# A change to a kernel

A Trainium2 kernel in raw Bass. Each change is traced through the code before it is run; then its result is given, and at the end why.

## The inputs

From the reference program:

~~~python
D_MODEL = 1024
BATCH = 1
SEQ = 256
DEPTH = 2
CHUNK = 64
N_MIXERS = 2
N_ATTN_LAYERS = (DEPTH + 1) // 2
N_HGRN_LAYERS = DEPTH // 2
A_HEADS = 8
A_HEAD_DIM = D_MODEL // (2 * A_HEADS)
A_QK_WIDTH = A_HEADS * 2 * A_HEAD_DIM
A_V_WIDTH = A_HEADS * 2 * A_HEAD_DIM
Q_BLOCK = 128
ROT_DIM = A_HEAD_DIM // 4
ROPE_THETA = 500000.0
H_EXPAND = 128
H_HEADS = D_MODEL // H_EXPAND
H_WIDTH = H_HEADS * H_EXPAND
H_VDIM = H_WIDTH // H_HEADS
N_EXPERTS = 64
N_GROUPS = 8
TOPK_GROUP = 4
TOP_K = 8
EXPERT_FF = D_MODEL // 4
ROUTED_SCALE = 2.5
MOE_BLOCK = 256
ALPHA = (2 * DEPTH) ** 0.25
BETA = (8 * DEPTH) ** -0.25
LN_EPS = 1e-5
kernel_name = "hybrid_diffattn_hgrn2_moe_deepnorm"
_drawn_inputs = setup_inputs
def setup_inputs(seed: int = 0) -> dict:
    key = jax.random.key(seed)
    ks = jax.random.split(key, 24)
    def nrm(k, shape, scale):
        return jax.random.normal(k, shape, jnp.float32) * scale
    x = nrm(ks[0], (BATCH, SEQ, D_MODEL), 1.0)
    attn_w_in = jnp.concatenate([
        nrm(ks[1], (N_ATTN_LAYERS, D_MODEL, 2 * A_QK_WIDTH), D_MODEL ** -0.5),
        nrm(ks[2], (N_ATTN_LAYERS, D_MODEL, A_V_WIDTH), BETA * D_MODEL ** -0.5)], axis=-1)
    attn_w_out = nrm(ks[3], (N_ATTN_LAYERS, A_V_WIDTH, D_MODEL), BETA * A_V_WIDTH ** -0.5)
    attn_lambda = nrm(ks[4], (N_ATTN_LAYERS, 4, A_HEAD_DIM), 0.1)
    attn_subln = 1.0 + nrm(ks[5], (N_ATTN_LAYERS, 2 * A_HEAD_DIM), 0.02)
    hgrn_w_in = jnp.concatenate([
        nrm(ks[6], (N_HGRN_LAYERS, D_MODEL, 2 * H_WIDTH), D_MODEL ** -0.5),
        nrm(ks[7], (N_HGRN_LAYERS, D_MODEL, H_WIDTH), BETA * D_MODEL ** -0.5),
        nrm(ks[8], (N_HGRN_LAYERS, D_MODEL, H_WIDTH), D_MODEL ** -0.5)], axis=-1)
    hgrn_w_out = nrm(ks[9], (N_HGRN_LAYERS, H_WIDTH, D_MODEL), BETA * H_WIDTH ** -0.5)
    hgrn_lower_bounds = nrm(ks[10], (DEPTH, H_WIDTH), 0.1)
    hgrn_norm = 1.0 + nrm(ks[11], (N_HGRN_LAYERS, H_VDIM), 0.02)
    moe_router = nrm(ks[12], (DEPTH, D_MODEL, N_EXPERTS), D_MODEL ** -0.5)
    moe_router_bias = nrm(ks[13], (DEPTH, N_EXPERTS), 0.01)
    moe_w_gate_up = nrm(ks[14], (DEPTH, N_EXPERTS, D_MODEL, 2 * EXPERT_FF), D_MODEL ** -0.5)
    moe_w_down = nrm(ks[15], (DEPTH, N_EXPERTS, EXPERT_FF, D_MODEL), BETA * EXPERT_FF ** -0.5)
    shared_w_gate_up = nrm(ks[16], (DEPTH, D_MODEL, 2 * EXPERT_FF), D_MODEL ** -0.5)
    shared_w_down = nrm(ks[17], (DEPTH, EXPERT_FF, D_MODEL), BETA * EXPERT_FF ** -0.5)
    ln_gain = 1.0 + nrm(ks[18], (DEPTH, 2, D_MODEL), 0.02)
    ln_bias = nrm(ks[19], (DEPTH, 2, D_MODEL), 0.02)
    return {"x": x, "attn_w_in": attn_w_in, "attn_w_out": attn_w_out, "attn_lambda": attn_lambda,
            "attn_subln": attn_subln, "hgrn_w_in": hgrn_w_in, "hgrn_w_out": hgrn_w_out,
            "hgrn_lower_bounds": hgrn_lower_bounds, "hgrn_norm": hgrn_norm, "moe_router": moe_router,
            "moe_router_bias": moe_router_bias, "moe_w_gate_up": moe_w_gate_up, "moe_w_down": moe_w_down,
            "shared_w_gate_up": shared_w_gate_up, "shared_w_down": shared_w_down,
            "ln_gain": ln_gain, "ln_bias": ln_bias}
def setup_inputs(seed=0):
    import zlib
    import numpy as np
    out = dict(_drawn_inputs(seed))
    spreads = {}
    factors = {'hgrn_lower_bounds': 5.786, 'hgrn_norm': 3.801}
    for name, (base, spread) in spreads.items():
        noise = np.random.default_rng([zlib.crc32(name.encode()), seed]).standard_normal(out[name].shape)
        drawn = base * np.exp(spread * noise) if base else spread * noise
        out[name] = jnp.asarray(drawn.astype(out[name].dtype))
    for name, factor in factors.items():
        out[name] = (out[name] * factor).astype(out[name].dtype)
    return out
~~~

## The kernel

This version passes the check below. Parts that the changes do not touch are left out, as marked.

~~~python
import math
from contextlib import ExitStack
import numpy as np
import concourse.bass as bass
from concourse import mybir
ALU = mybir.AluOpType
ACT = mybir.ActivationFunctionType
AX = mybir.AxisListType.X
F32 = mybir.dt.float32
F32R = mybir.dt.float32r
I32 = mybir.dt.int32
P = 128
SEQ, D = 256, 1024
TT = SEQ // P
J = D // P
DEPTH = 2
CHUNK = 64
BANK = 512
HALVES = D // BANK
# ... lines 20 to 26 left out
FF = D // 4
FT = FF // P
SLOTS = 64
PAIRS = NE // 2
RESIDUAL_AT = 8
SHARED_AT = 20
# ... lines 33 to 82 left out
ITEMS = []
# ... lines 84 to 97 left out
def build_trunk(nc, x_in, attn_w_in, attn_w_out, attn_lambda, attn_subln, hgrn_w_in, hgrn_w_out,
# ... lines 99 to 105 left out
    with ctx:
# ... lines 107 to 119 left out
        y_hi = sb("y_hi", [P, HALVES, BANK], F32R)
        y_lo = sb("y_lo", [P, HALVES, BANK], F32R)
# ... lines 122 to 126 left out
        ps = ctx.enter_context(nc.psum_tensor("ps", [P, 8, BANK], F32))
# ... lines 128 to 132 left out
        def gate_up_of(slot):
# ... lines 134 to 146 left out
        mask_r, ident_r = y_hi[:, 0, 0:P + SEQ], y_hi[:, 1, 0:P]
# ... lines 148 to 158 left out
        xg = part(work, 0, 2, J, P)
        sh_hidT = part(work, 5632, FT * SEQ)
        silu, hid, hidT = part(work, 2048, 2, FF), part(work, 2560, 2, FF), part(work, 3072, 2, FT, P)
# ... lines 162 to 172 left out
        gate_slot = part(small, 66, 2)
        ovf_cols = small[:, 68:70]
        stats = part(small, 203, TT, HALVES, 6)
# ... lines 176 to 219 left out
        ovf_cols_ok, ovf_row_ps, ovf_ok = sem("ovf_cols_ok"), sem("ovf_row_ps"), sem("ovf_ok")
        sh_ps, sh_silu, sh_hid, shT_ps, shT_ev = sem("sh_ps"), sem("sh_silu"), sem("sh_hid"), sem("shT_ps"), sem("shT_ev")
        pick_ok, xg_ps, xg_ev, gu_ps = sem("pick_ok"), sem("xg_ps"), sem("xg_ev"), sem("gu_ps")
        silu_ok, hid_ok, hidT_ps, hidT_ev = sem("silu_ok"), sem("hid_ok"), sem("hidT_ps"), sem("hidT_ev")
        dn_ps, yhi_ok, ylo_ok, moe_ps = sem("dn_ps"), sem("yhi_ok"), sem("ylo_ok"), sem("moe_ps")
        sdn_ps = sem("sdn_ps")
        mask_ok, alpha_ok, gates_ok = sem("mask_ok"), sem("alpha_ok"), sem("gates_ok")
        scores_clear, sq_ok = sem("scores_clear"), sem("sq_ok")
        dve_chain, act_chain = sem("dve_chain"), sem("act_chain")
        OV = [{n: sem(f"o{layer}_{n}") for n in ("gu_in", "dn_in", "pick", "xps", "xev", "gups", "silu", "hid", "tps", "tev", "dps", "yhi", "ylo", "done")}
# ... lines 230 to 233 left out
        def expert_gu(layer, e):
            w = moe_w_gate_up[layer]
            w = w[e] if isinstance(e, int) else w[bass.ds(e, 1)].rearrange("a d n -> (a d) n")
            return w.rearrange("(p j) n -> p (j n)", j=J)
        def expert_dn(layer, e):
            w = moe_w_down[layer]
            w = w[e] if isinstance(e, int) else w[bass.ds(e, 1)].rearrange("a d n -> (a d) n")
            return w.rearrange("(p j) n -> p (j n)", j=FT)
        def last_use(k):
            name, layer, c = ITEMS[k]
            return {"in": (proj_ps, 12 * layer + 2 * c + 2), "out": (outp_ps, 4 * layer + 2 * c + 2),
                    "ln": (x_ready, 4 * layer + 2 * c + 2), "sgu": (sh_ps, TT * (layer + 1)), "sdn": (sdn_ps, layer + 1)}[name]
        @block.sync
        def _(sp):
            def load_item(k):
                name, layer, c = ITEMS[k]
# ... lines 250 to 255 left out
                elif name == "out":
# ... lines 257 to 259 left out
                elif name == "ln":
                    for i, v in enumerate((ln_gain, ln_bias)):
                        sp.dma_start(buf[:, i * D:(i + 1) * D], v[layer, c:c + 1, :].broadcast_to([P, D])).then_inc(stream_in[k % 2], 16)
                    return
                elif name == "sgu":
                    dst, src = buf, shared_w_gate_up[layer].rearrange("(p j) n -> p (j n)", j=J)
                else:
                    dst, src = buf[:, 0:DN], shared_w_down[layer].rearrange("(p j) n -> p (j n)", j=FT)
# ... lines 268 to 278 stand in the diff
            def load_last_pair(layer):
                g, e = layer * PAIRS + PAIRS - 1, NE - 2
                sp.wait_ge(gu_ps, g - 1)
                for part_, arrived in enumerate((gu_in[2:4], tail_gu_in)):
                    cols = slice(part_ * GU // 2, (part_ + 1) * GU // 2)
                    for i in range(2):
                        sp.dma_start(gate_up_of(2 + i)[:, cols], expert_gu(layer, e + i)[:, cols]).then_inc(arrived[i], 16)
                sp.wait_ge(dn_ps, 2 * g - 2)
                for half, arrived in enumerate((dn_in[2:4], tail_dn_in)):
                    cols = slice(half * BANK, (half + 1) * BANK)
                    for i in range(2):
                        dst, src = (v.rearrange("p (f n) -> p f n", f=FT)[:, :, cols] for v in (down_of(2 + i), expert_dn(layer, e + i)))
# ... lines 291 to 308 left out
            for layer in range(DEPTH):
# ... lines 310 to 312 left out
                sp.dma_start(w_router[:], rows(moe_router[layer])).then_inc(router_in, 16)
                sp.dma_start(bias_row[:], moe_router_bias[layer:layer + 1, :].broadcast_to([P, NE])).then_inc(bias_in, 16)
                prefetch_at = ITEM["out", 0, 0] if layer == 0 else k
                while ITEMS[k] != ("ln", layer, 1):
                    if k == prefetch_at:
                        load_pair(layer, 0, 0, 0, down_parts=(0, 1)[:2 - layer])
                    load_item(k)
                    k += 1
# ... lines 321 to 327 stand in the diff
                        sp.wait_ge(outp_ps, 4 * (layer + 1))
                        load_pair(layer, 1, 2, 1, parts=(1,), down_parts=())
# ... lines 330 to 337 stand in the diff
                        load_pair(layer, it * 2 + u, it * 4 + 2 * u, u)
                load_pair(layer, PAIRS - 2, NE - 4, 0)
                load_last_pair(layer)
                load_item(k)
                k += 1
                s = OV[layer]
                sp.wait_ge(ovf_ok, layer + 1)
                n = sp.value_load(ovf_list[0:1, 0:1], min_val=0, max_val=OVF - 1)
                with sp.If(n > 0):
                    sp.wait_ge(dn_ps, 2 * PAIRS * (layer + 1))
                    with sp.Fori(0, n) as i:
                        e = sp.value_load(ovf_list[0:1, bass.ds(i + 1, 1)], min_val=0, max_val=NE - 1)
                        sp.wait_ge(s["done"], i + 1)
                        sp.dma_start(gate_up_of(0), expert_gu(layer, e)).then_inc(s["gu_in"], 16)
# ... lines 352 to 362 left out
        def _(pe):
            def item(name, layer, c):
                k = ITEM[name, layer, c]
                n = sum(2 if ITEMS[i][0] == "ln" else 1 for i in range(k % 2, k + 1, 2))
# ... lines 367 to 398 left out
            def turn_heads(o, tt, hh, bank):
                for i in range(4):
                    h = 4 * hh + i
                    t = pe.transpose(ps[:, bank, i * P:(i + 1) * P], o[:, tt, h * P:(h + 1) * P], ident)
                t.then_inc(oT_ps, 1)
            def out_unit(layer, c, tt, heads):
                w = item("out", layer, c).rearrange("p (h n) -> p h n", h=HEADS)
                for h in heads:
                    t = pe.matmul(ps[:, tt * HALVES + c, :], oT[:, h, tt * P:(tt + 1) * P], w[:, h, :],
# ... lines 408 to 421 left out
            def turn(r):
# ... lines 423 to 474 left out
            turn(0)
            turn(1)
            unit(4)
            turn(2)
            turn(3)
# ... lines 480 to 488 left out
            turn(4)
            turn(5)
# ... lines 491 to 493 left out
            turn(6)
            turn(7)
# ... lines 496 to 522 left out
            for c in range(HALVES):
# ... lines 524 to 526 left out
            def gather(g, r, bank=4):
                if r == 0:
                    pe.wait_ge(pick_ok, g + 2)
                if bank == 4:
                    pe.wait_ge(xg_ev, 3 * g + r)
                for i in range(2):
                    j = 2 * r + i
                    for n, (tt, half) in enumerate([(tt, half) for tt in range(TT) for half in (x_hi, x_lo)]):
                        t = pe.matmul(ps[:, bank, i * 2 * P:(i + 1) * 2 * P].rearrange("p (u c) -> p u c", u=2),
                                      half[:, tt, j, :], pick[:, :, tt, :], start=(n == 0), stop=(n == 3))
                t.then_inc(xg_ps, 1)
            def turn_pick(g, u, gates, bank=4):
                if not isinstance(g, int) or g % PAIRS:
                    pe.wait_ge(xg_ev, 3 * g + (4, 2)[u])
                for tt in range(TT):
                    pe.transpose(ps[:, bank, tt * P:(tt + 1) * P], pick[:, u, tt, :].bitcast(F32), ident)
                for tt in range(TT):
# ... lines 544 to 550 stand in the diff
                    pe.wait_ge(gu_in[2 * u + i], turn)
                for j in range(J):
                    if last and j == J // 2:
                        for i in range(2):
                            pe.wait_ge(tail_gu_in[i], 16 * (g // PAIRS + 1))
                    if rounds and j % 2 == 0:
# ... lines 557 to 563 stand in the diff
            def turn_hidden(g, u, layer, first):
                pe.wait_ge(hid_ok, g + 1)
                if first:
                    pe.wait_ge(shT_ev, TT * layer + 1)
                for f in range(FT):
                    t = pe.transpose(ps[:, 6, f * P:(f + 1) * P], hid[:, u, f:FF:FT], ident)
                t.then_inc(hidT_ps, 1)
            def down(g, u, half, turn, last=False):
                if half == 0:
                    pe.wait_ge(hidT_ev, g + 1)
                    for i in range(2):
                        pe.wait_ge(dn_in[2 * u + i], turn)
                elif last:
                    for i in range(2):
                        pe.wait_ge(tail_dn_in[i], 16 * (g // PAIRS + 1))
                for f in range(FT):
                    for i in range(2):
                        a, b = i * SLOTS, (i + 1) * SLOTS
                        at = f * D + half * BANK
                        t = pe.matmul(ps[a:b, 5 + 2 * half, :], hidT[:, u, f, a:b],
                                      down_of(2 * u + i)[:, at:at + BANK], start=(f == 0), stop=(f == FT - 1))
                t.then_inc(dn_ps, 1)
            def scatter(g, u, half, first=False, last=False):
                pe.wait_ge(ylo_ok, 2 * g + half + 1)
                if half == 0:
                    pe.wait_ge(xg_ev, 3 * g + (5, 3)[u])
                for tt in range(TT):
                    for y in (y_hi, y_lo):
                        pe.matmul(ps[:, tt * HALVES + half, :], place[:, u, tt * P:(tt + 1) * P], y[:, half, :],
                                  start=first and y is y_hi, stop=last and y is y_lo, skip_group_check=True)
            def experts(layer):
# ... lines 595 to 620 left out
                base = layer * PAIRS
                def turn_shared(tt):
                    pe.wait_ge(sh_hid, TT * layer + tt + 1)
                    if tt:
                        pe.wait_ge(hidT_ev, base + SHARED_AT)
                    for f in range(FT):
                        t = pe.transpose(ps[:, 6, BANK // 2 + f * P:BANK // 2 + (f + 1) * P], hid[:, 1, f:FF:FT], ident)
                    t.then_inc(shT_ps, 1)
                def turn_list():
                    pe.wait_ge(ovf_cols_ok, layer + 1)
                    for i in range(2):
                        a = P + NE + i * OVF
                        t = pe.matmul(ps[0:1, 0, a:a + OVF], ovf_cols[:, i:i + 1], ident[:, 0:OVF], start=True, stop=True)
                    t.then_inc(ovf_row_ps, 1)
                def shared_down():
                    pe.wait_ge(shT_ev, TT * (layer + 1))
                    w = item("sdn", layer, 0)
                    for tt in range(TT):
                        for half in range(HALVES):
                            for f in range(FT):
                                t = pe.matmul(ps[:, tt * HALVES + half, :], sh_hidT[:, f * SEQ + tt * P:f * SEQ + (tt + 1) * P],
# ... lines 642 to 644 left out
                def residual():
                    pe.wait_ge(alpha_ok, 2)
                    for tt in range(TT):
                        for half in range(HALVES):
                            for a in (alpha_hi, alpha_lo):
                                for part_ in (x_hi, x_lo):
                                    pe.matmul(ps[:, tt * HALVES + half, :].rearrange("t (p j) -> t p j", j=J), a[:],
                                              part_[:, tt, :, 64 * half:64 * (half + 1)].rearrange("t j p -> t p j"),
# ... lines 653 to 682 stand in the diff
                        turn_pick(g + 1, 1, gates(e + 2))
                    down(g, u, 0, turn)
                    if ahead:
                        gather(g + 1, 2)
# ... lines 687 to 694 stand in the diff
                    with pe.Fori(a, b) as it:
                        for u in range(2):
                            step(it * 2 + u, it * 4 + 2 * u, u, it * 16 + (first_turn + 16))
                first_turn = 16 * (PAIRS // 2) * layer
# ... lines 699 to 706 stand in the diff
                shared_gate_up(1)
                turn_shared(1)
                shared_down()
                steps(SHARED_AT // 2, PAIRS // 2 - 1)
                for p in range(PAIRS - 2, PAIRS):
                    step(p, 2 * p, p % 2, first_turn + 16 * (p // 2 + 1), last=(p == PAIRS - 1))
                scatter(base + PAIRS - 1, 1, 1, last=True)
                s = OV[layer]
                n = pe.value_load(ovf_list[0:1, 0:1], min_val=0, max_val=OVF - 1)
                with pe.If(n > 0):
                    pe.drain().then_inc(s["done"], 1)
                    with pe.Fori(0, n) as i:
# ... lines 719 to 737 left out
                        for j in range(J):
                            t = pe.matmul(ps[:, 5, :], xg[:, 0, j, :], gate_up_of(0)[:, j * BANK:(j + 1) * BANK],
                                          start=(j == 0), stop=(j == J - 1))
                        t.then_inc(s["gups"], 1)
                        pe.wait_ge(s["hid"], i + 1)
                        for f in range(FT):
                            t = pe.transpose(ps[:, 6, f * P:(f + 1) * P], hid[:, 0, f:FF:FT], ident)
# ... lines 745 to 747 left out
                        for half in range(HALVES):
                            for f in range(FT):
                                at = f * D + half * BANK
                                t = pe.matmul(ps[:, 5 + 2 * half, :], hidT[:, 0, f, :], down_of(0)[:, at:at + BANK],
                                              start=(f == 0), stop=(f == FT - 1))
                        t.then_inc(s["dps"], 1)
                        pe.wait_ge(s["ylo"], i + 1)
                        for half in range(HALVES):
                            for tt in range(TT):
                                for y in (y_hi, y_lo):
                                    pe.matmul(ps[:, tt * HALVES + half, :], place[:, 0, tt * P:(tt + 1) * P], y[:, half, :],
                                              start=False, stop=(y is y_lo), skip_group_check=True)
# ... lines 760 to 774 left out
            def level(i):
# ... lines 776 to 779 left out
                bank = level_bank(i)
# ... lines 781 to 788 left out
                elif m == 64:
# ... lines 790 to 794 left out
                else:
                    for h in range(HEADS):
                        for tt in range(TT):
                            for q in range(4):
# ... lines 799 to 803 left out
                                t = pe.matmul(ps[32 * q:32 * q + 32, bank, 32 * k:32 * k + 32], lhs, rhs,
# ... lines 805 to 843 left out
        def _(act):
# ... lines 845 to 849 left out
            def f(out_, in_, func=ACT.Copy, **kw):
                return nc.scalar.activation(out_, in_, func, **kw)
# ... lines 852 to 856 left out
            def out_copy(n, tt, hh, bank, gain):
                act.wait_ge(oT_ps, n + 1)
                f(oT[:, 4 * hh:4 * hh + 4, tt * P:(tt + 1) * P], ps[:, bank, :].rearrange("p (h t) -> p h t", h=4),
# ... lines 860 to 894 left out
            def weights(h):
# ... lines 896 to 919 left out
            for h in range(3):
                project(5 + h)
                weights(h)
# ... lines 923 to 928 left out
            weights(3)
# ... lines 930 to 935 left out
            weights(4)
# ... lines 937 to 939 left out
            weights(5)
# ... lines 941 to 944 left out
            weights(6)
            head_out(6)
            weights(7)
# ... lines 948 to 952 left out
            def experts(layer):
                act.wait_ge(logit_ps, layer + 1)
                f(score, ps[:, 4, 0:P].rearrange("p (a e) -> p a e", a=TT), ACT.Sigmoid).then_inc(score_ok, 1)
                base = layer * PAIRS
                def shared_silu(tt):
                    act.wait_ge(sh_ps, TT * layer + tt + 1)
                    f(silu[:, 1, :], ps[:, 5, 0:FF], ACT.Silu).then_inc(sh_silu, 1)
                def shared_turned(tt):
                    act.wait_ge(shT_ps, TT * layer + tt + 1)
                    f(sh_hidT.rearrange("p (f a c) -> p f a c", f=FT, a=TT)[:, :, tt, :],
                      ps[:, 6, BANK // 2:BANK].rearrange("p (f c) -> p f c", f=FT)).then_inc(shT_ev, 1)
                def gathered(g, r, bank=4):
                    act.wait_ge(xg_ps, 3 * g + r + 1)
                    f(xg[:, :, 2 * r:2 * r + 2, :].rearrange("p u j c -> p j u c"),
                      ps[:, bank, :].rearrange("p (j u c) -> p j u c", j=2, u=2)).then_inc(xg_ev, 1)
                def placed(g, u, bank=4):
                    act.wait_ge(xg_ps, 3 * g + (5, 3)[u])
# ... lines 970 to 994 stand in the diff
                        placed(g + 1, 0)
                def steps(a, b):
                    with act.Fori(a, b) as it:
                        for u in range(2):
                            step(it * 2 + u, u)
# ... lines 1000 to 1007 stand in the diff
                steps(SHARED_AT // 2, PAIRS // 2 - 1)
                step(PAIRS - 2, 0)
                step(PAIRS - 1, 1, last=True)
                s = OV[layer]
                act.wait_ge(ovf_ok, layer + 1)
                n = act.value_load(ovf_list[0:1, 0:1], min_val=0, max_val=OVF - 1)
                with act.If(n > 0):
                    act.wait_ge(s["done"], 1)
                    act.drain().then_inc(s["xev"], 1)
                    with act.Fori(0, n) as i:
                        for r in range(2):
                            act.wait_ge(s["xps"], i * 3 + (r + 1))
                            f(xg[:, 0, 4 * r:4 * r + 4, :], ps[:, 4, :].rearrange("p (j c) -> p j c", j=4)).then_inc(s["xev"], 1)
                        act.wait_ge(s["xps"], i * 3 + 3)
                        f(place[:, 0, :], ps[:, 4, 0:SEQ])
                        f(gate_slot[:, 0:1], ps[:, 4, SEQ:SEQ + 1]).then_inc(s["xev"], 1)
                        act.wait_ge(s["gups"], i + 1)
                        f(silu[:, 0, :], ps[:, 5, 0:FF], ACT.Silu).then_inc(s["silu"], 1)
                        act.wait_ge(s["tps"], i + 1)
                        f(hidT[:, 0, :, :], ps[:, 6, 0:SEQ].rearrange("p (f c) -> p f c", f=FT)).then_inc(s["tev"], 1)
                        act.wait_ge(s["dps"], i + 1)
                        for half in range(HALVES):
                            t = f(y_hi[:, half, :], ps[:, 5 + 2 * half, :])
# ... lines 1031 to 1035 left out
            def project_rows(n):
# ... lines 1037 to 1039 left out
                f(dst, ps[:, n % 4, :], ACT.Copy if n < 24 else ACT.Silu).then_inc(proj_ev, 1)
# ... lines 1041 to 1049 left out
            def exponentials(i):
# ... lines 1051 to 1057 left out
                elif m == 64:
# ... lines 1059 to 1063 left out
            def pieces(i):
# ... lines 1065 to 1068 left out
                elif i == 1:
# ... lines 1070 to 1077 left out
            for i in range(4):
                act.wait_ge(proj_ps, n + 1)
                f(h_qT[:, 2 * i:2 * i + 2, :], ps[:, n % 4, :].rearrange("p (h t) -> p h t", h=2), ACT.Silu).then_inc(proj_ev, 1)
# ... lines 1081 to 1115 left out
        def _(dve):
# ... lines 1117 to 1123 left out
            stt = nc.vector.scalar_tensor_tensor
            def wait_item(name, layer, c):
                k = ITEM[name, layer, c]
                n = sum(2 if ITEMS[i][0] == "ln" else 1 for i in range(k % 2, k + 1, 2))
# ... lines 1128 to 1134 left out
            def layer_norm(n, outp=None):
# ... lines 1136 to 1138 left out
                else:
                    w = wait_item("ln", n // 2, n % 2)
# ... lines 1141 to 1149 left out
                def finish(tt, source=None):
# ... lines 1151 to 1155 left out
                    stt(out=x[:, tt, :], in0=x[:, tt, :], scalar=rstd[:, tt:tt + 1], in1=w[:, D:2 * D],
                        op0=ALU.mult, op1=ALU.add).then_inc(x_ready, 1)
# ... lines 1158 to 1172 left out
            def split_x(layer, tt):
                dve.wait_ge(xhi_ok, TT * layer + tt + 1)
                tt_op(x_lo[:, tt, :, :], x[:, tt, :].rearrange("t (p j) -> t j p", j=J),
                      x_hi[:, tt, :, :].bitcast(F32), ALU.subtract).then_inc(x_split, 1)
# ... lines 1177 to 1179 left out
            ts_op(alpha_hi[:], ident, ALPHA, None, ALU.mult).then_inc(alpha_ok, 1)
            dve.wait_ge(alpha_ok, 1)
            stt(out=alpha_lo[:], in0=ident, scalar=ALPHA, in1=alpha_hi[:].bitcast(F32), op0=ALU.mult, op1=ALU.subtract).then_inc(alpha_ok, 1)
# ... lines 1183 to 1190 left out
            tt_op(lb_e, lb_e, lb_max[:, None, :].broadcast_to([P, DEPTH, HEADS]), ALU.subtract).then_inc(lb_exp_in, 1)
# ... lines 1192 to 1218 left out
            def front(h):
# ... lines 1220 to 1223 left out
                ts_op(row_max[:, u, :], row_max[:, u, :], -SUB ** -0.5, None, ALU.mult).then_inc(nmax_ok, 1)
            def back(h):
# ... lines 1226 to 1232 left out
                for tile in range(2):
                    t = ts_op(probs[:, u, 1, keys[tile]], probs[:, u, 1, keys[tile]], row_scale[:, 2 * tile + 1:2 * tile + 2], None, ALU.mult)
# ... lines 1235 to 1237 left out
                for tile in range(2):
                    t = stt(out=diff[:, u, keys[tile]], in0=probs[:, u, 0, keys[tile]], scalar=row_scale[:, 2 * tile:2 * tile + 1],
                            in1=probs[:, u, 1, keys[tile]], op0=ALU.mult, op1=ALU.add)
# ... lines 1241 to 1243 left out
            def mean_square(hh):
                dve.wait_ge(o_ev, 4 * hh + 4)
                ts_op(of_heads(o_sq, hh), of_heads(o_sq, hh), 1.0 / P, EPS, ALU.mult, ALU.add).then_inc(ms_ok, 1)
            def norm_heads(hh):
# ... lines 1248 to 1250 left out
                link(ts_op(rs, rs, 1.0 - LAMBDA_INIT, None, ALU.mult))
                for tt in range(TT):
                    v = a_o[:, tt, hh * BANK:(hh + 1) * BANK].rearrange("p (h n) -> p h n", h=4)
                    t = tt_op(v, v, rs[:, tt, :][:, :, None].broadcast_to([P, 4, P]), ALU.mult)
# ... lines 1255 to 1284 left out
            def route(layer):
# ... lines 1286 to 1300 left out
                link(tt_op(t4, t4, lower, ALU.mult))
# ... lines 1302 to 1304 left out
                link(ts_op(g_pen, g_rank, -1.0, BIG, ALU.add, ALU.mult))
                kg = kept.rearrange("p a (g e) -> p (a g) e", e=GE)
                link(tt_op(kg, groups, g_rank[:, :, None].broadcast_to([P, TT * NG, GE]), ALU.mult))
# ... lines 1308 to 1317 left out
                link(tt_op(gate, score, chosen, ALU.mult))
# ... lines 1319 to 1321 left out
                stt(out=slot, in0=ps[:, 0, 0:P].rearrange("p (a e) -> p a e", a=TT), scalar=-NO_SLOT, in1=chosen,
                    op0=ALU.add, op1=ALU.mult).then_inc(route_ok, 1)
            def scale_gates():
                link(nc.vector.reciprocal(w_sum, w_sum))
                link(ts_op(w_sum, w_sum, ROUTED_SCALE, None, ALU.mult))
                tt_op(gate, gate, w_sum[:, :, None].broadcast_to([P, TT, NE]), ALU.mult).then_inc(gates_ok, 1)
            def list_overflow(layer):
                for b in range(1, BLOCKS):
                    t = ts_op(flags[:, (b - 1) * NE:b * NE], ps[:, 0, P:P + NE], float(b * SLOTS), None, ALU.is_gt)
                link(t)
                ones = const("ones")[:, 0:1].broadcast_to([P, EXTRA])
                link(nc.vector.tensor_tensor_scan(flags_sum, ones, flags, 0.0, ALU.mult, ALU.add))
                link(tt_op(listed, flags_sum, flags, ALU.subtract))
                link(stt(out=listed, in0=listed, scalar=const("row"), in1=flags, op0=ALU.is_equal, op1=ALU.mult))
                for i, name in enumerate(("ovf_e", "ovf_b")):
                    link(tt_op(listed_id, listed, const(name), ALU.mult))
                    t = nc.vector.tensor_reduce(ovf_cols[:, i:i + 1], listed_id, AX, ALU.add)
                    if i == 0:
                        link(t)
                t.then_inc(ovf_cols_ok, 1)
            def read_list(layer):
                dve.wait_ge(ovf_row_ps, layer + 1)
                nc.vector.tensor_copy(ovf_list[:, 0:1], flags_sum[0:1, EXTRA - 1:EXTRA])
                nc.vector.tensor_copy(ovf_list[:, 1:1 + 2 * OVF], ps[0:1, 0, P + NE:P + NE + 2 * OVF]).then_inc(ovf_ok, 1)
            def shared(layer, tt):
                dve.wait_ge(sh_silu, TT * layer + tt + 1)
                tt_op(hid[:, 1, :], silu[:, 1, :], ps[:, 5, FF:2 * FF], ALU.mult).then_inc(sh_hid, 1)
            def experts(layer):
# ... lines 1350 to 1352 left out
                route(layer)
                dve.wait_ge(route_ok, layer + 1)
                base = layer * PAIRS
                iota = const("iota")[:, 0:SLOTS][:, None, None, :].broadcast_to([P, TT, 2, SLOTS])
                def one_hot(g, e, u):
                    if u == 0 and (not isinstance(g, int) or g):
                        dve.wait_ge(xg_ps, 3 * g)
# ... lines 1360 to 1389 stand in the diff
                step(PAIRS - 1, 0, 1, more=False)
                s = OV[layer]
                n = dve.value_load(ovf_list[0:1, 0:1], min_val=0, max_val=OVF - 1)
                with dve.If(n > 0):
                    nc.vector.memset(pick[:, 0, :, SLOTS:P].bitcast(F32), 0.0)
                    with dve.Fori(0, n) as i:
                        e = dve.value_load(ovf_list[0:1, bass.ds(i + 1, 1)], min_val=0, max_val=NE - 1)
# ... lines 1397 to 1401 left out
                        dve.wait_ge(s["silu"], i + 1)
                        stt(out=hid[:, 0, :], in0=silu[:, 0, :], scalar=gate_slot[:, 0:1], in1=ps[:, 5, FF:2 * FF],
                            op0=ALU.mult, op1=ALU.mult).then_inc(s["hid"], 1)
                        dve.wait_ge(s["yhi"], i + 1)
                        for half in range(HALVES):
                            t = tt_op(y_lo[:, half, :], ps[:, 5 + 2 * half, :], y_hi[:, half, :].bitcast(F32), ALU.subtract)
# ... lines 1408 to 1414 left out
            for h in range(HEADS):
                t = ts_op(h_b[:, h, :], h_b[:, h, :], lb_rest[:, h:h + 1], lb_low[:, h:h + 1], ALU.mult, ALU.add)
            link(t)
            link(ts_op(h_kT, h_b, -1.0, 1.0, ALU.mult, ALU.add))
# ... lines 1419 to 1422 left out
            for h in range(HEADS):
                for c in range(SEQ // CHUNK):
                    v = h_b[:, h, c * CHUNK:(c + 1) * CHUNK]
                    t = nc.vector.tensor_tensor_scan(v, const("ones")[:, 0:CHUNK], v, 0.0, ALU.mult, ALU.add)
            link(t)
            b4 = h_b.rearrange("p h (c t) -> p h c t", c=4)
            def exponents(i):
# ... lines 1430 to 1432 left out
                last = b4[:, :, :, CHUNK - 1:CHUNK]
                A4 = A.rearrange("p h (c t) -> p h c t", c=4)
                wide = [P, HEADS, CHUNK]
                if m == 128:
                    link(tt_op(c01, last[:, :, 0], last[:, :, 1], ALU.add))
                    tt_op(A4[:, :, 0], c01.broadcast_to(wide), b4[:, :, 0], ALU.subtract)
                    tt_op(A4[:, :, 1], last[:, :, 1].broadcast_to(wide), b4[:, :, 1], ALU.subtract)
                    t = tt_op(A4[:, :, 3], b4[:, :, 3], last[:, :, 2].broadcast_to(wide), ALU.add)
                elif m == 64:
                    t = tt_op(A4[:, :, 0::2], last[:, :, 0::2].broadcast_to([P, HEADS, 2, CHUNK]), b4[:, :, 0::2], ALU.subtract)
                else:
                    a, b = (v.rearrange("p h t -> p (h t)").rearrange("p (n s m) -> p n s m", s=2, m=m) for v in (A, h_b))
                    mid = b[:, :, 0, m - 1:m].broadcast_to([P, HEADS * SEQ // (2 * m), m])
                    tt_op(a[:, :, 1], b[:, :, 1], mid, ALU.subtract)
                    t = tt_op(a[:, :, 0], mid, b[:, :, 0], ALU.subtract)
                t.then_inc(expo_ok, 1)
            def factors(i):
# ... lines 1450 to 1454 left out
                tt_op(a[:, :, 1], a[:, :, 1], q[:, :, 1], ALU.mult)
                tt_op(a[:, :, 0], a[:, :, 0], k[:, :, 0], ALU.mult).then_inc(lev_ok, 1)
# ... lines 1457 to 1481 left out
            ts_op(o_sq, o_sq, 1.0 / P, EPS, ALU.mult, ALU.add).then_inc(ms_ok, 1)
            dve.wait_ge(root_ok, 3)
            link(nc.vector.reciprocal(o_rs, o_rs))
            for tt in range(TT):
                for hh in range(2):
                    r = o_rs[:, tt * HEADS + 4 * hh:tt * HEADS + 4 * hh + 4][:, :, None].broadcast_to([P, 4, P])
                    t = tt_op(h_o[:, tt, hh * BANK:(hh + 1) * BANK].rearrange("p (h n) -> p h n", h=4),
                              ps[:, 4 + 2 * tt + hh, :].rearrange("p (h n) -> p h n", h=4), r, ALU.mult)
            link(t)
            for n in range(24, 28):
                dve.wait_ge(proj_ev, n + 1)
                v = (slice(None), n % 2, slice((n - 24) // 2 * BANK, ((n - 24) // 2 + 1) * BANK))
                tt_op(h_o[v], h_o[v], h_gate[v], ALU.mult).then_inc(on_ok, 1)
# ... lines 1495 to 1511 left out
~~~

## The check

Each version is built for the chip and then run in the instruction-level simulator with its race detector on. The run must end, and the outputs must be finite and agree with the reference within bounds. A version can fail by a data race, a semaphore race, a deadlock, NaN or inf, wrong values, a read of memory that it has not written, or a refusal by the build. The simulator fills memory that was never written with NaN and refuses most reads of bytes that still belong to an earlier tile. The race detector takes semaphore waits and drains, with what follows from them, as order. Queue order serves between TensorE's matmuls and transposes, except in the row-tile case below; on another engine it does not order a compute instruction's write after an earlier compute instruction's read, whatever the distance. It also counts as data races, when nothing orders them, two engines on one PSUM bank and 32-partition quadrant, reads included; two matmuls from different row tiles of one tiling mode into one bank and quadrant; and two Pool instructions in which different Q7 cores both read or both write the same 16 partitions, the cores being counted from each operand's start partition. A wait on an engine's compute instruction covers its earlier compute instructions. Most reads of SBUF or PSUM bytes last written under another tensor's name are refused, padding included.

## Change 1, to the kernel above

~~~diff
--- before.py
+++ after.py
@@ -268,11 +268,11 @@
                 sp.dma_start(dst, src).then_inc(stream_in[k % 2], 16)
             def load_pair(layer, p, e, u, parts=(0, 1), down_parts=(0, 1)):
                 g = layer * PAIRS + p
-                if not isinstance(g, int) or g >= 2:
+                if parts and (not isinstance(g, int) or g >= 2):
                     sp.wait_ge(gu_ps, g - 1)
                 for i in parts:
                     sp.dma_start(gate_up_of(2 * u + i), expert_gu(layer, e + i)).then_inc(gu_in[2 * u + i], 16)
-                if not isinstance(g, int) or g >= 2:
+                if down_parts and (not isinstance(g, int) or g >= 2):
                     sp.wait_ge(dn_ps, 2 * g - 2)
                 for i in down_parts:
                     sp.dma_start(down_of(2 * u + i), expert_dn(layer, e + i)).then_inc(dn_in[2 * u + i], 16)
@@ -321,7 +321,7 @@
                     if ITEMS[k] == ("out", 1, 1):
                         sp.wait_ge(lev_ps, 6)
                         load_pair(1, 0, 0, 0, parts=(), down_parts=(1,))
-                    if ITEMS[k - 1] == ("out", layer, 1):
+                    if ITEMS[k - 1] == (("out", 0, 1), ("ln", 1, 0))[layer]:
                         sp.wait_ge(oT_ev, 4 * (layer + 1))
                         load_pair(layer, 1, 2, 1, parts=(0,), down_parts=(0,))
                     if ITEMS[k] == ("sdn", layer, 0):
@@ -330,8 +330,10 @@
                         sp.wait_ge(x_ready, 4 * layer + 2)
                         load_pair(layer, 1, 2, 1, parts=(), down_parts=(1,))
                         sp.dma_start(stream[:, k % 2, :], expert_gu(layer, 4)).then_inc(gu_in[0], 16)
-                        load_pair(layer, 2, 4, 0, parts=(1,))
-                        load_pair(layer, 3, 6, 1)
+                        load_pair(layer, 2, 4, 0, parts=(1,), down_parts=())
+                        load_pair(layer, 3, 6, 1, down_parts=())
+                        load_pair(layer, 2, 4, 0, parts=())
+                        load_pair(layer, 3, 6, 1, parts=())
                         sp.wait_ge(gu_ps, layer * PAIRS + 3)
                 with sp.Fori(2, PAIRS // 2 - 1) as it:
                     for u in range(2):
@@ -544,7 +546,7 @@
                     t = pe.matmul(ps[:, bank, SEQ:SEQ + 2], pick[:, u, tt, :].bitcast(F32), gates(tt),
                                   start=(tt == 0), stop=(tt == TT - 1))
                 t.then_inc(xg_ps, 1)
-            def gate_up(g, u, turn, weights=gate_up_of, rounds=False, last=False):
+            def gate_up(g, u, turn, weights=gate_up_of, rounds=False, last=False, bank=5):
                 if not rounds:
                     pe.wait_ge(xg_ev, 3 * g + (4, 1)[u])
                 for i in range(2):
@@ -557,7 +559,7 @@
                         pe.wait_ge(xg_ev, 3 * g + j // 2 + 1)
                     for i in range(2):
                         a, b = i * SLOTS, (i + 1) * SLOTS
-                        t = pe.matmul(ps[a:b, 5, :], xg[:, u, j, a:b],
+                        t = pe.matmul(ps[a:b, bank, :], xg[:, u, j, a:b],
                                       weights(2 * u + i)[:, j * BANK:(j + 1) * BANK],
                                       start=(j == 0), stop=(j == J - 1))
                 t.then_inc(gu_ps, 1)
@@ -653,30 +655,42 @@
                                               start=False, stop=False, skip_group_check=True)
                 def gates(e):
                     return lambda tt: gate[:, tt, e:e + 2] if isinstance(e, int) else gate[:, tt, bass.ds(e, 2)]
-                def step(p, e, u, turn, last=False, first=False):
+                def first_pairs():
+                    g, turn = base, first_turn + 16
+                    gate_up(g, 0, turn, rounds=True)
+                    pe.wait_ge(gates_ok, layer + 1)
+                    turn_pick(g, 0, gates(0))
+                    turn_list()
+                    turn_shared(0)
+                    turn_pick(g + 1, 1, gates(2))
+                    gate_up(g + 1, 1, turn, bank=7)
+                    turn_hidden(g, 0, layer, True)
+                    down(g, 0, 0, turn)
+                    pe.wait_ge(hid_ok, g + 2)
+                    down(g, 0, 1, turn)
+                    gather(g + 2, 0)
+                    pe.wait_ge(ovf_ok, layer + 1)
+                    for half in range(HALVES):
+                        scatter(g, 0, half, first=True)
+                    turn_hidden(g + 1, 1, layer, False)
+                    gather(g + 2, 1)
+                    for half in range(HALVES):
+                        down(g + 1, 1, half, turn)
+                        gather(g + 2, 2 + half)
+                    scatter(g + 1, 1, 0)
+                    turn_pick(g + 2, 0, gates(4))
+                def step(p, e, u, turn, last=False):
                     g = base + p
                     ahead = u == 1 and not last
-                    if isinstance(p, int) and p == 1:
-                        pe.wait_ge(ylo_ok, 2 * g - 1)
                     if isinstance(p, int) and p == 2:
                         k = ITEM["sdn", layer, 0]
                         gate_up(g, u, turn, lambda n: gate_up_of(n) if n else stream[:, k % 2, :])
                     else:
-                        gate_up(g, u, turn, rounds=first, last=last)
-                    if first:
-                        pe.wait_ge(gates_ok, layer + 1)
-                        turn_pick(base, 0, gates(0))
-                        turn_list()
-                        turn_shared(0)
+                        gate_up(g, u, turn, last=last)
                     if ahead:
                         gather(g + 1, 0)
-                    if isinstance(p, int) and p == 1:
-                        pe.wait_ge(ovf_ok, layer + 1)
-                        for half in range(HALVES):
-                            scatter(g - 1, 0, half, first=True)
-                    elif not first:
-                        scatter(g - 1, 1 - u, 1)
-                    turn_hidden(g, u, layer, first)
+                    scatter(g - 1, 1 - u, 1)
+                    turn_hidden(g, u, layer, False)
                     if ahead:
                         gather(g + 1, 1)
                     if u == 0:
@@ -687,8 +701,7 @@
                     down(g, u, 1, turn, last)
                     if ahead:
                         gather(g + 1, 3)
-                    if not first:
-                        scatter(g, u, 0, last=last)
+                    scatter(g, u, 0, last=last)
                     if ahead:
                         turn_pick(g + 1, 0, gates(e + 2))
                 def steps(a, b):
@@ -699,8 +712,9 @@
                 for r in range(4):
                     gather(base, r, bank=(1, 2, 3, 7)[r])
                 pe.wait_ge(sh_hid, TT * layer + 1)
-                for p in range(4):
-                    step(p, 2 * p, p % 2, first_turn + 16 * (p // 2 + 1), first=(p == 0))
+                first_pairs()
+                for p in (2, 3):
+                    step(p, 2 * p, p % 2, first_turn + 16 * (p // 2 + 1))
                 steps(2, RESIDUAL_AT // 2)
                 residual()
                 steps(RESIDUAL_AT // 2, SHARED_AT // 2)
@@ -970,25 +984,45 @@
                     f(place[:, u, :], ps[:, bank, 0:SEQ])
                     f(gate_slot[0:SLOTS, u:u + 1], ps[0:SLOTS, bank, SEQ:SEQ + 1])
                     f(gate_slot[SLOTS:P, u:u + 1], ps[SLOTS:P, bank, SEQ + 1:SEQ + 2]).then_inc(xg_ev, 1)
-                def step(p, u, last=False, first=False):
+                def gate_silu(g, u, bank=5):
+                    act.wait_ge(gu_ps, g + 1)
+                    f(silu[:, u, :], ps[:, bank, 0:FF], ACT.Silu).then_inc(silu_ok, 1)
+                def hidden_turned(g, u):
+                    act.wait_ge(hidT_ps, g + 1)
+                    f(hidT[:, u, :, :], ps[:, 6, 0:SEQ].rearrange("p (f c) -> p f c", f=FT)).then_inc(hidT_ev, 1)
+                def high_part(g, half):
+                    act.wait_ge(dn_ps, 2 * g + half + 1)
+                    f(y_hi[:, half, :], ps[:, 5 + 2 * half, :]).then_inc(yhi_ok, 1)
+                def first_pairs():
+                    g = base
+                    gate_silu(g, 0)
+                    placed(g, 0)
+                    shared_turned(0)
+                    placed(g + 1, 1)
+                    gate_silu(g + 1, 1, bank=7)
+                    hidden_turned(g, 0)
+                    for half in range(HALVES):
+                        high_part(g, half)
+                    gathered(g + 2, 0)
+                    hidden_turned(g + 1, 1)
+                    gathered(g + 2, 1)
+                    for half in range(HALVES):
+                        high_part(g + 1, half)
+                        gathered(g + 2, 2 + half)
+                    placed(g + 2, 0)
+                def step(p, u, last=False):
                     g = base + p
                     ahead = u == 1 and not last
-                    act.wait_ge(gu_ps, g + 1)
-                    f(silu[:, u, :], ps[:, 5, 0:FF], ACT.Silu).then_inc(silu_ok, 1)
-                    if first:
-                        placed(g, 0)
-                        shared_turned(0)
+                    gate_silu(g, u)
                     if ahead:
                         gathered(g + 1, 0)
-                    act.wait_ge(hidT_ps, g + 1)
-                    f(hidT[:, u, :, :], ps[:, 6, 0:SEQ].rearrange("p (f c) -> p f c", f=FT)).then_inc(hidT_ev, 1)
+                    hidden_turned(g, u)
                     if ahead:
                         gathered(g + 1, 1)
                     if u == 0:
                         placed(g + 1, 1)
                     for half in range(HALVES):
-                        act.wait_ge(dn_ps, 2 * g + half + 1)
-                        f(y_hi[:, half, :], ps[:, 5 + 2 * half, :]).then_inc(yhi_ok, 1)
+                        high_part(g, half)
                         if ahead:
                             gathered(g + 1, 2 + half)
                     if ahead:
@@ -1000,8 +1034,7 @@
                 shared_silu(0)
                 for r in range(4):
                     gathered(base, r, bank=(1, 2, 3, 7)[r])
-                step(0, 0, first=True)
-                step(1, 1)
+                first_pairs()
                 steps(1, SHARED_AT // 2)
                 shared_silu(1)
                 shared_turned(1)
@@ -1360,30 +1393,43 @@
                     s = slot[:, :, e:e + 2] if isinstance(e, int) else slot[:, :, bass.ds(e, 2)]
                     tt_op(pick[:, u, :, :].rearrange("p a (e c) -> p a e c", e=2), iota,
                           s[:, :, :, None].broadcast_to([P, TT, 2, SLOTS]), ALU.is_equal).then_inc(pick_ok, 1)
+                def hidden(g, u, bank=5):
+                    dve.wait_ge(silu_ok, g + 1)
+                    dve.wait_ge(xg_ev, 3 * g + (5, 3)[u])
+                    stt(out=hid[:, u, :], in0=silu[:, u, :], scalar=gate_slot[:, u:u + 1], in1=ps[:, bank, FF:2 * FF],
+                        op0=ALU.mult, op1=ALU.mult).then_inc(hid_ok, 1)
+                def low_part(g, half):
+                    dve.wait_ge(yhi_ok, 2 * g + half + 1)
+                    tt_op(y_lo[:, half, :], ps[:, 5 + 2 * half, :], y_hi[:, half, :].bitcast(F32),
+                          ALU.subtract).then_inc(ylo_ok, 1)
+                def first_pairs():
+                    hidden(base, 0)
+                    hidden(base + 1, 1, bank=7)
+                    one_hot(base + 2, 4, 0)
+                    one_hot(base + 3, 6, 1)
+                    for g in (base, base + 1):
+                        for half in range(HALVES):
+                            low_part(g, half)
                 def step(p, e, u, more=True):
                     g = base + p
                     if u == 1 and more:
                         one_hot(g + 1, e + 2, 0)
                         one_hot(g + 2, e + 4, 1)
-                    dve.wait_ge(silu_ok, g + 1)
-                    dve.wait_ge(xg_ev, 3 * g + (5, 3)[u])
-                    stt(out=hid[:, u, :], in0=silu[:, u, :], scalar=gate_slot[:, u:u + 1], in1=ps[:, 5, FF:2 * FF],
-                        op0=ALU.mult, op1=ALU.mult).then_inc(hid_ok, 1)
+                    hidden(g, u)
                     for half in range(HALVES):
-                        dve.wait_ge(yhi_ok, 2 * g + half + 1)
-                        tt_op(y_lo[:, half, :], ps[:, 5 + 2 * half, :], y_hi[:, half, :].bitcast(F32),
-                              ALU.subtract).then_inc(ylo_ok, 1)
+                        low_part(g, half)
+                def steps(a, b):
+                    with dve.Fori(a, b) as it:
+                        for u in range(2):
+                            step(it * 2 + u, it * 4 + 2 * u, u)
                 one_hot(base, 0, 0)
                 one_hot(base + 1, 2, 1)
                 scale_gates()
                 shared(layer, 0)
                 list_overflow(layer)
                 read_list(layer)
-                def steps(a, b):
-                    with dve.Fori(a, b) as it:
-                        for u in range(2):
-                            step(it * 2 + u, it * 4 + 2 * u, u)
-                steps(0, SHARED_AT // 2)
+                first_pairs()
+                steps(1, SHARED_AT // 2)
                 shared(layer, 1)
                 steps(SHARED_AT // 2, PAIRS // 2 - 1)
                 step(PAIRS - 2, 0, 0, more=False)
~~~

### Trace

1. Hunks in order.
 - SP `load_pair`: the waits on `gu_ps` and `dn_ps` become conditional on `parts` and `down_parts`.
 - SP prefetch: layer 1's load of pair 1 part 0 moves from after ("out",1,1) to after ("ln",1,0).
 - SP start of experts: the gate/up loads of pairs 2 and 3 come before their down loads.
 - PE `gate_up`: new parameter `bank`.
 - PE `first_pairs` replaces steps 0 and 1. It touches banks 0-3 (scatter), 4 (gather, pick), 5 and 7 (gate/up, down) and 6 (hidden).
 - ACT: helpers and its own `first_pairs`, with silu of pair 1 from bank 7.
 - DVE: helpers and `first_pairs`, with both hiddens first, then one_hots, then four `low_part`s.

2. Counts per semaphore over pairs 0 and 1, base = 0.
 - PE `xg_ps`: four initial gathers give 1..4, `turn_pick(g,0)` 5, `turn_pick(g+1,1)` 6, gathers for g+2 7, 8, 9, 10, `turn_pick(g+2,0)` 11.
 - ACT's waits: `gathered(0,r)` r+1; `placed(0,0)` 0+5; `placed(1,1)` 3+3=6; `gathered(2,r)` 6+r+1 = 7..10; `placed(2,0)` 6+5=11. They match.
 - `xg_ev`: 1..4, 5, 6, 7..10, 11, in that ACT order.

3. PE waits on `xg_ev`. `gate_up(0,0,rounds)` waits 1..4. `turn_pick(0,0)` has g%PAIRS equal to 0, so no wait in that branch; bank 4 was then last used by the router scores. `turn_pick(1,1)` waits 3+2=5, met by `placed(0,0)`, which has read bank 4. `gate_up(1,1)` waits 3+1=4, so xg is complete. `gather(2,0)` waits 6, after `placed(1,1)`. `gather(2,1)` waits 7, and so on to 9. `turn_pick(2,0)` waits 6+4=10. `scatter(0,0,0)` waits 5 and `scatter(1,1,0)` waits 3+3=6: placed. Every number is met.

4. Does `gather(2,0)` overwrite anything? It reads `pick` after `pick_ok` ≥ 4: one_hots 0, 1, 2, 3 give 1, 2, 3, 4. DVE's `one_hot(2,4,0)` waits `xg_ps` ≥ 6, so both turn_picks of the old `pick` are done. `one_hot(3,6,1)` has u=1 and follows that wait. DVE reaches it after `hidden(1,1)`, which needs `silu_ok` 2 and `xg_ev` 3+3=6. Good. ACT's `gathered(2,0)` writes all of `xg[:, :, 0:2]`, which `gate_up(1,1)` reads; it waits `xg_ps` 7, incremented by a PE gather after that gate_up. Ordered.

5. Bank 7. Initial `gather(base,3,bank=7)` writes it and ACT reads it at `xg_ev` 4; `gate_up(1,1,bank=7)` waits `xg_ev` ≥ 4. ACT then silu-reads bank 7 columns 0:FF, and DVE `hidden` reads FF:2FF after `silu_ok` 2. So the two reads are ordered. `down(0,0,1)` writes bank 7 (5+2·1), after `pe.wait_ge(hid_ok, g + 2)`: hid_ok 2 is `hidden(1,1)`, which follows the silu. Closed. Do the `hid_ok` counts hold? It counts one per pair; `shared` uses `sh_hid`. In layer 1, g=32 and wait 34: consistent.

6. Bank 5. The shared gate/up used bank 5 before (`sh_ps`, silu, `shared`), and PE has `pe.wait_ge(sh_hid, TT * layer + 1)`. `gate_up(0,0)` writes 5; ACT silu, then DVE `hidden(0,0)` → hid_ok 1. `turn_hidden(0)` waits hid_ok 1, then `down(0,0,0)` writes 5. Ordered. `down(1,1,0)` writes bank 5 again while ACT `high_part(0,0)` and DVE `low_part(0,0)` must be done: PE did `scatter(0,0,0)` with `ylo_ok` ≥ 1 and half 1 with ≥ 2 beforehand. Bank 7 in `down(1,1,1)` likewise. Closed.

7. Next, bank 5 for pair 2: `gate_up(2,0)` in step(2) writes bank 5 after `down(1,1,0)`; readers are `high_part(1,0)` and `low_part(1,0)` → `ylo_ok` 3. `scatter(1,1,0)` waits `ylo_ok` 2+0+1=3 before it. Closed. Bank 7 of pair 1 half 1: step(2) `scatter(1,1-0=1,1)` waits ylo_ok 4 before `down(2,0,1)`. Closed.

8. y_hi reuse: ACT `high_part(1,0)` writes `y_hi[:,0]`, waiting dn_ps 3, from `down(1,1,0)`, after the scatters of pair 0. PE FIFO completion covers the reads. `high_part(1,1)` waits 4. DVE `low_part(1,half)` writes y_lo after yhi_ok 3 and 4: transitive. `placed(2,0)` rewrites `place[:,0]` and `gate_slot` column 0: xg_ps 11 follows scatters of pair 0; is DVE's read of gate_slot in `hidden(0,0)` ordered? PE waited hid_ok 2. For `placed(1,1)`, slot u=1 was last read by the prior layer's or an earlier user; it waits xg_ps 6, on PE after `turn_shared(0)`.

9. Bank 6 and hid. `turn_shared(0)` writes bank 6 columns 256 on from `hid[:,1]`; ACT `shared_turned(0)` reads it. DVE `hidden(1,1)` writes `hid[:,1]`: is it after PE's read in `turn_shared`? It waits xg_ev 6, from `placed(1,1)` after xg_ps 6, after turn_shared on PE. Ordered. `turn_hidden(0, first=True)` waits `shT_ev` TT·layer+1, and ACT does `shared_turned(0)` early. `turn_hidden(1,1)` writes bank 6 while ACT `hidden_turned(0)` may read: `down(0,0,0)` waited hidT_ev 1. Closed. silu[:,1] written by `gate_silu(1,1)` against `shared`'s read: PE waited sh_hid. Closed; silu slot 0 unaffected.

10. Deadlock between queues. ACT order: silu0, placed0, shared_turned, placed(1,1), silu1, hidden_turned0, high 0/0, 0/1, gathered(2,0)... PE supplies gu 1, pick 5, shT, pick 6, gu 2, hidT 1, dn 1, dn 2, gather 7, scatters, hidT 2, gather 8, dn 3, gather 9, dn 4, gather 10, pick 11. Identical order. PE's `down(0,0,1)` needs hid_ok 2, which needs silu1, available. PE's `gather(2,0)` needs pick_ok 4: after `hidden(1,1)` DVE waits only for `xg_ps` 6, which PE's `turn_pick(g+1,1)` has raised before that gather. `turn_list` needs `ovf_cols_ok`, then DVE `read_list` waits for `ovf_row_ps`, then `hidden`. PE reaches turn_hidden later. No cycle. But `turn_list` writes bank 0, whose reads end at `ovf_ok`, waited before the scatters into banks 0-3. Closed. ACT's early gathers from banks 1-3 are read by xg_ev 4.

11. DVE loop: `steps(1, 10)` covers pairs 2..19, formerly 0..19. Step(2) u=0 has no one_hot; step(3) makes one_hot(4) and (5). pick_ok then 6, `gather(4,0)` waits g+2=6. Consistent. In the loop e = it·4+2u: step(3) gives e=6, one_hot e+2=8 for pair 4. Correct. ACT `steps(1,...)` likewise starts at pair 2.
 `steps` is now defined before use.

12. PE step(2) has u=0: does it still `turn_pick(g+1,1)` as the old one? Yes, guarded by `if u == 0`. In `first_pairs` pair 1's is `gates(2)`, pair 2's `gates(4)`: matching one_hot's e. For p=3 `turn_pick(4,0,gates(8))`. Fine.

13. SP loads. Layer 0: pair 1 gate/up part 0, g=1, no waits. Layer 1: g=33; `load_pair(1,1,2,1,parts=(0,),down_parts=(0,))` waits gu_ps 32, dn_ps 64: all done in layer 0. Its position: `ITEMS[k-1] == ("ln",1,0)` after `load_item`; `oT_ev` 8 then. Is "ln",1,0 in the range before ("ln",layer,1)? The loop stops there, so ln 0 is loaded inside it if ITEMS places it earlier; the ITEMS order is left out. If ("sgu",..) or the check for sdn comes between, the load still precedes the later ones. Moving later, with the same oT_ev wait, weakens nothing for buffer reuse; `stream_in` counts are unaffected. Could SP stall on `load_item(ln,1,0)` for last_use of k−2? That is x_ready or outp progress which does not need pair 1's weights.

14. Skipped waits. `load_pair(0,0,...,down_parts=(0,1))` has g<2. Layer 1 `parts=()` with down_parts (1,): waits dn_ps 62, fine. `parts=(1,), down_parts=()` for pair 1: gu_ps 32 remains. For pair 2: `gu_in[0]` stream load, then parts (1,) waits gu_ps g−1 = 1 (pair 0's gate_up). Pair 3 gate/up waits gu_ps 2, pair 1's gate_up, which precedes any need of pair 2. Down of pair 2: dn_ps 2·2−2=2, both halves of pair 0; pair 3: 4. All met before step(2). `sp.wait_ge(gu_ps, 3)` follows. PE's gu_ps 3 needs gu_in for pair 2: loaded already. Closed.
 The stream load into `stream[:, k%2]` sits where it did.

15. gu_in increments: each semaphore still gets one 16 per turn in order; the gate/up of the next turn is issued after the gu_ps wait of the previous reader, which waited for the earlier turn. gu_in[0]'s stream load of turn 2 has no gu_ps wait: could its partial increments satisfy PE's turn-1 wait? Pair 0's load was earlier; the Trainium skill on DMA warns of two DMAs sharing one semaphore, since intermediate counts mix. Order before the change: the same stream load preceded the gu_ps wait, following `x_ready` and pair 1's loads. For layer 0 the intervening `load_pair(0,1,...,down_parts=(1,))` has g=1 and no wait either way. For layer 1 the skipped gu_ps 32 proves nothing about pair 0 of layer 1. Thus the change alters no wait here; the race detector's view depends on left-out lines (330-332), unchanged by this diff.

16. `tail_gu_in`, `last` steps: unchanged. `step(p..., first=)` has no remaining callers with `first`. PE removed `wait_ge(ylo_ok, 2g−1)`, which guarded bank 5 at pair 1; pair 1 now uses bank 7. Accumulation: `scatter(g,0,half,first=True)` starts banks 0-3, `scatter(1,1,0)` later adds; the second half is in step(2). Same-quadrant use of bank 7 by halves a:b uses disjoint quadrants and K=128.

17. One doubt remains: `hidden(1,1)` reads `ps[:,7]` on DVE while ACT could access bank 7: ACT next touches it in high_part(0,1), waiting dn_ps 2, after hid_ok 2. Closed. DVE `low_part(0,0)` on bank 5 against ACT `high_part(0,1)` on bank 7: different banks. ACT's `placed` on bank 4 against PE: xg_ev. DVE's one_hot uses SBUF only.

18. Weighing: every traced bank, buffer and count closes. The riskiest access is `gate_up(g + 1, 1, turn, bank=7)` followed by `down(g, 0, 1, turn)` on the same bank, closed by `pe.wait_ge(hid_ok, g + 2)`. The residual doubt is the left-out ITEMS order. The forecast is a pass.

Verdict before the run: it passes the check (chance of passing: 82 in 100).

### Result

The version passed the check.

## Why change 1 passed

A near version deadlocked:

~~~text
DeadlockException: Deadlock detected!
simulate(): machine quiescent with 52 timeline(s) still parked — deadlock:
  core 0 I-4446: parked on SemWait { wait: SyncWait { sync_type: semaphore, id: 182, ant_name: Some("xg_ps"), wait_mode: sem_ge_imm, wait_value: Some(1), wait_reg: None }, receive_overhead_ns: 8 }
  core 0 I-5427: parked on SemWait { wait: SyncWait { sync_type: semaphore, id: 185, ant_name: Some("silu_ok"), wait_mode: sem_ge_imm, wait_value: Some(1), wait_reg: None }, receive_overhead_ns: 11 }
[cut]
~~~

From that version to this one:

~~~diff
--- before.py
+++ after.py
@@ -1423,4 +1423,10 @@
                         for u in range(2):
                             step(it * 2 + u, it * 4 + 2 * u, u)
+                one_hot(base, 0, 0)
+                one_hot(base + 1, 2, 1)
+                scale_gates()
+                shared(layer, 0)
+                list_overflow(layer)
+                read_list(layer)
                 first_pairs()
                 steps(1, SHARED_AT // 2)
~~~

The place that could most easily break is the DVE block in which `steps` was moved up and `first_pairs()` put in. The lines before that call must stay. `one_hot(base, 0, 0)` and `one_hot(base + 1, 2, 1)` raise `pick_ok` to 1 and 2 in layer 0, and the first `gather` waits `pick_ok` at g + 2 = 2.

The near version lacks these six lines. DVE then enters `first_pairs()` at `hidden(base, 0)`, whose first wait is `silu_ok` 1. ACT's first `gathered(base, 0, bank=1)` waits `xg_ps` 1, which PE raises only after the `pick_ok` wait. Gate/up and silu come later still. The message shows waits for exactly `xg_ps` 1 and `silu_ok` 1. They are likely ACT's and DVE's, since the message names no engine, and the PE wait is not in the printed part.

Here both one-hots run before anything that depends on silu: in layer 0 `one_hot` skips its `xg_ps` wait, and in layer 1 it waits 96, which layer 0's 32 pairs supply. After that the three engines' `first_pairs` keep one matching order, and bank 7 is held by `pe.wait_ge(hid_ok, g + 2)`. The deciding rule, that a wait needs an increment reachable before it, comes from the code and the message.

On a chip. No chip run of this version is shown, and a pass in the simulator leaves that open.

The trace in hindsight. The forecast was right. Steps 2 to 4 and 10 decided it: the `xg_ps` counts 1 to 11, the `xg_ev` waits, `pick_ok` 1 to 4 and the matching order of the queues all recount. Step 4 counts the one-hots of pairs 0 and 1, but no step tests the first gather's `pick_ok` 2, the wait that the near version starves.

Step 15 is false in "left-out lines (330-332)": the third hunk prints them, as the `x_ready` wait, `load_pair(layer, 1, 2, 1, parts=(), down_parts=(1,))` and the `stream` load. Step 13 rested on the left-out `ITEMS` order. The pass settles that doubt and the shared `gu_in[0]` doubt for the simulator only.

To carry over. When a first round of a pipeline is rewritten as its own function, check that the lines before its call still give each engine's first wait its increments, here the one-hots that feed the first gather's `pick_ok`, before tracing the new order.
